# A change to a kernel

A Trainium2 kernel in raw Bass. Each change is traced through the code before it is run; then its result is given, and at the end why.

## The inputs

From the reference program:

~~~python
D_MODEL = 2048
BATCH = 1
SEQ = 256
DEPTH = 2
DEC_BATCH = 8
DEC_SEQ = 4
PAST_LEN = 256
PAGE_SIZE = 128
CONV_CH = D_MODEL // 2
CONV_WIDTH = 3
HEAD_DIM = 128
N_HEADS = (D_MODEL - CONV_CH) // HEAD_DIM
N_KV = 2
GQA = N_HEADS // N_KV
ATT_W = N_HEADS * HEAD_DIM
KV_W = N_KV * HEAD_DIM
CMP_LEN = 32
CMP_STRIDE = 16
SEL_BLOCK = 64
N_SELECT = 8
WINDOW = 512
Q_BLOCK = 128
ROPE_THETA = 10000.0
EPS = 1e-6
NEG = -1e30
FORCE_SCORE = 1e3
N_BRANCH_KV = 4
_IN_SIZES = (CONV_CH, CONV_CH, CONV_CH, CONV_CH, ATT_W, KV_W, KV_W, KV_W, KV_W, KV_W, KV_W, 3 * N_HEADS, ATT_W)
_IN_OFFS = tuple(sum(_IN_SIZES[:i]) for i in range(len(_IN_SIZES) + 1))
N_IN = _IN_OFFS[-1]
kernel_name = 'nsa_shortconv_parallel_hybrid_step'
_drawn_inputs = setup_inputs
def setup_inputs(seed: int = 0) -> dict:
    key = jax.random.key(seed)
    ks = jax.random.split(key, 19)
    n_pages = PAST_LEN // PAGE_SIZE
    n_used = DEC_BATCH * n_pages
    n_pool = n_used + n_used // 4
    wbuf = min(WINDOW, PAST_LEN)
    nrm = lambda k, shape, s: s * jax.random.normal(k, shape, jnp.float32)
    page_table = jax.random.permutation(ks[0], n_pool)[:n_used].reshape(DEC_BATCH, n_pages).astype(jnp.int32)
    return {
        'x_prompt': nrm(ks[1], (BATCH, SEQ, D_MODEL), 1.0),
        'x_sample': nrm(ks[2], (DEC_BATCH, DEC_SEQ, D_MODEL), 1.0),
        'cache_kv': nrm(ks[3], (DEPTH, n_pool, PAGE_SIZE, N_BRANCH_KV, N_KV, HEAD_DIM), 1.0),
        'cache_win': nrm(ks[4], (DEPTH, DEC_BATCH, wbuf, 2, N_KV, HEAD_DIM), 1.0),
        'state_conv': nrm(ks[5], (DEPTH, DEC_BATCH, CONV_WIDTH - 1, CONV_CH), 1.0),
        'page_table': page_table,
        'c_prompt': nrm(ks[6], (BATCH, D_MODEL), 1.0),
        'c_sample': nrm(ks[7], (DEC_BATCH, D_MODEL), 1.0),
        'w_ada': nrm(ks[8], (DEPTH, D_MODEL, 3 * D_MODEL), D_MODEL ** -0.5),
        'b_ada': nrm(ks[9], (DEPTH, 3 * D_MODEL), 0.01),
        'g_pre': 1.0 + nrm(ks[10], (DEPTH, D_MODEL), 0.1),
        'w_in': nrm(ks[11], (DEPTH, D_MODEL, N_IN), D_MODEL ** -0.5),
        'conv_w': nrm(ks[12], (DEPTH, CONV_WIDTH, CONV_CH), CONV_WIDTH ** -0.5),
        'cmp_pe': nrm(ks[13], (DEPTH, 2, CMP_LEN, HEAD_DIM), 0.1),
        'cmp_w1': nrm(ks[14], (DEPTH, 2, CMP_LEN * HEAD_DIM, HEAD_DIM), (CMP_LEN * HEAD_DIM) ** -0.5),
        'cmp_w2': nrm(ks[15], (DEPTH, 2, HEAD_DIM, HEAD_DIM), HEAD_DIM ** -0.5),
        'g_grp': 1.0 + nrm(ks[16], (DEPTH, D_MODEL), 0.1),
        'w_out': nrm(ks[17], (DEPTH, CONV_CH + ATT_W, D_MODEL), D_MODEL ** -0.5),
        'g_post': 1.0 + nrm(ks[18], (DEPTH, D_MODEL), 0.1),
    }
def setup_inputs(seed=0):
    import zlib
    import numpy as np
    out = dict(_drawn_inputs(seed))
    spreads = {}
    factors = {'b_ada': 2.777}
    for name, (base, spread) in spreads.items():
        noise = np.random.default_rng([zlib.crc32(name.encode()), seed]).standard_normal(out[name].shape)
        drawn = base * np.exp(spread * noise) if base else spread * noise
        out[name] = __import__('jax').numpy.asarray(drawn.astype(out[name].dtype))
    for name, factor in factors.items():
        out[name] = (out[name] * factor).astype(out[name].dtype)
    return out
~~~

## The kernel

This version passes the check below. Parts that the changes do not touch are left out, as marked.

~~~python
from contextlib import ExitStack
import concourse.bass as bass
from concourse import mybir
import numpy as np
F32 = mybir.dt.float32
F32R = mybir.dt.float32r
ALU = mybir.AluOpType
ACT = mybir.ActivationFunctionType
AX_X = mybir.AxisListType.X
P = 128
DEPTH, DM, SEQ, NB, TS = 2, 2048, 256, 8, 4
KT = DM // P
NTS = NB * TS
T = SEQ + NTS
PAST, PAGE = 256, 128
NC_CONV, NH, NKV, HD = 1024, 8, 2, 128
GQA = NH // NKV
N_IN = 4 * NC_CONV + NH * HD + 6 * NKV * HD + 3 * NH + NH * HD
COL_Q, COL_KV = 4 * NC_CONV, 4 * NC_CONV + NH * HD
COL_G = COL_KV + 6 * NKV * HD
COL_Z = COL_G + 3 * NH
# ... lines 22 to 27 stand in the diff
CH = 2 * P
N_SELECT, SEL_BLOCK, WINDOW = 8, 64, 512
assert max(-(-SEQ // SEL_BLOCK), N_SELECT) == N_SELECT == max(-(-(PAST + TS) // SEL_BLOCK), N_SELECT)
assert WINDOW > PAST + TS and (NBLK * STRIDE + CMP_LEN - 1) > PAST + TS - 1
C_ID, C_COS, C_SIN, C_TRI = 0, P, P + T, P + 2 * T
# ... lines 33 to 35 left out
C_SUM = C_GM + NG
C_END = C_SUM + ROWS
# ... lines 38 to 62 left out
class Counts:
# ... lines 64 to 74 left out
    def take(self, name, k=1):
        self.n[name] = self.n.get(name, 0) + k
        return self.sems[name], self.value(name)
    def give(self, name, k=1):
        self.n[name] = self.n.get(name, 0) + k
        return self.sems[name], k
    def same(self, name):
        return self.sems[name], self.value(name)
    def ahead(self, name, k=1):
        return self.sems[name], self.value(name) + k
    def skip(self, name, k=1):
        self.n[name] = self.n.get(name, 0) + k
# ... lines 87 to 94 left out
            assert known == d, (name, loop, known, d)
            self.n[name] = before.get(name, 0) + trips * d
PROMPT = {s: (s // 3, s % 3) for s in range(12)}
SAMPLE = {0: (0, 0), 2: (0, 1), 4: (0, 2), 7: (1, 0), 9: (1, 1), 11: (1, 2)}
# ... lines 99 to 106 stand in the diff
y_hi y_hl y_sq ya_ready yb_ready z_t""".split()
def program(nc, per, ins, outs, consts, spill):
    (x_prompt, x_sample, cache_kv, cache_win, state_conv, page_table, c_prompt, c_sample, w_ada, b_ada, g_pre,
     w_in, conv_w, cmp_pe, cmp_w1, cmp_w2, g_grp, w_out, g_post) = ins
    y_p, y_s, kv_p, kv_s, win_p, win_s, conv_p, conv_s = outs
    with ExitStack() as ctx:
        def sb(name, shape, dt=F32):
            return ctx.enter_context(nc.sbuf_tensor(name, shape, dt))
        raw = sb("raw", [P, 2, KT * CH])
        w_hi = sb("w_hi", [P, 2, KT, P], F32R)
        w_lo = sb("w_lo", [P, 2, KT, P], F32R)
        xT = sb("xT", [P, KT * T])
# ... lines 119 to 136 stand in the diff
        vec = sb("vec", [P, 120])
        w2 = sb("w2", [P, 2, P])
        mod = sb("mod", [P, 48, ROWS])
        cHL = sb("cHL", [P, KT, 2 * ROWS], F32R)
        kcT = sb("kcT", [P, (NSEQ + 2) * NBLK])
        cact = sb("cact", [P, 2, (NSEQ + 2) * NBLK])
# ... lines 143 to 148 left out
        sqp = sb("sqp", [P, T])
        rs = sb("rs", [P, T])
        gtok = sb("gtok", [P, 2, NG])
        gsm = sb("gsm", [P, 4, 3])
# ... lines 153 to 168 stand in the diff
        xsrow = X[0:2 * NB, 0:4, :].rearrange("p a b -> p (a b)")
        uorow = X[0:2 + 2 * NB, 0:4, :].rearrange("p a b -> p (a b)")
        ps = [ctx.enter_context(nc.psum_tensor(f"ps{i}", [P, 512], F32)) for i in range(8)]
        proj = [ps[0], ps[1]]
        pmisc, ptr, pS, pSs, pPT, pO = ps[2], ps[3], ps[4], ps[5], ps[6], ps[7]
        pOs = pmisc
        sems = {n: ctx.enter_context(nc.semaphore(n)) for n in SEMS}
        block = ctx.enter_context(nc.Block())
        def apart(eng):
            eng.sem_inc(sems["apart"], 1)
        class Loop:
            def __init__(self, eng, c, name, trips):
                self.eng, self.c, self.name, self.trips = eng, c, name, trips
            def __enter__(self):
                apart(self.eng)
                self.f = self.eng.Fori(0, self.trips)
                i = self.f.__enter__()
                self.before = self.c.enter(self.name, i)
                return i
            def __exit__(self, *a):
                if a[0]:
                    return False
                self.c.leave(self.name, self.before, self.trips)
                return self.f.__exit__(*a)
        @block.sync
        def _(sp):
            c = Counts(sp, sems, per.setdefault("sp", {}))
            sp.dma_start(cst[:, :], consts).then_inc(*c.give("const_in", 16))
            for i in range(2):
                sp.dma_start(raw[:, 0, i * DM:(i + 1) * DM], x_prompt[0, i * P:(i + 1) * P, :]).then_inc(*c.give("x_in", 16))
            sp.dma_start(raw[0:NTS, 1, 0:DM], x_sample.rearrange("b t d -> (b t) d")).then_inc(*c.give("x_in", 16))
            sp.dma_start(raw[0:1, 1, DM:2 * DM], c_prompt).then_inc(*c.give("c_in", 16))
            sp.dma_start(raw[1:ROWS, 1, DM:2 * DM], c_sample).then_inc(*c.give("c_in", 16))
            sp.dma_start(pages[:, :], page_table.rearrange("b (o g) -> o (b g)", o=1)).then_inc(*c.give("const_in", 16))
            sp.wait_ge(*c.same("const_in"))
            def chunk(slot, src):
                sp.wait_ge(*c.take("lo_ready", 2))
# ... lines 206 to 212 stand in the diff
                            "l b t c g d -> (l b t) (c g d)")
                    else:
                        apart(sp)
                        page = sp.value_load(pages[0:1, bass.ds(b * 2 + pg, 1)], min_val=0, max_val=cache_kv.shape[1] - 1)
# ... lines 217 to 223 stand in the diff
                    sp.dma_start(stage[lo:lo + n, 0, 0:P], src[bass.ds(l, 1), :].rearrange(
                        "l (k p) -> (l k) p", p=P)).then_inc(*c.give("vec_in", 16))
                sp.dma_start(stage[96:120, 0, 0:P], conv_w[bass.ds(l, 1)].rearrange(
                    "l i (k p) -> (l i k) p", p=P)).then_inc(*c.give("vec_in", 16))
                sp.dma_start(stage[0:64, 1, 0:P], cmp_pe[bass.ds(l, 1)].rearrange("l i j d -> (l i j) d")).then_inc(
# ... lines 229 to 237 stand in the diff
                    for s in range(2):
                        chunk(s, wcols(w_ada, l, i * 512 + s * CH + 2 * DM))
                for i in range(5):
                    for s in range(2):
                        chunk(s, wcols(w_in, l, COL_Q + (2 * i + s) * CH))
                        if i == 0 and s == 1:
                            sp.wait_ge(*c.same("x_spill"))
# ... lines 245 to 261 stand in the diff
                        for kind, off in enumerate((1, 2, 3, 0)):
                            s = kind % 2
                            chunk(s, wcols(w_in, l, off * NC_CONV + g * 512 + m * CH))
                            if kind < 2:
# ... lines 266 to 280 stand in the diff
            mm, tr = nc.tensor.matmul, nc.tensor.transpose
            pe.wait_ge(*c.take("const_in", 32))
            pe.wait_ge(*c.take("x_in", 48))
            pe.wait_ge(*c.take("mem_set"))
            for k in range(KT):
                b = k % 2
                pe.wait_ge(*c.take(f"bank{b}"))
                for i in range(2):
                    tr(proj[b][:, i * P:(i + 1) * P], raw[:, 0, i * DM + k * P:i * DM + (k + 1) * P], ident)
                tr(proj[b][:, SEQ:T], raw[0:NTS, 1, k * P:(k + 1) * P], ident[0:NTS, 0:NTS]).then_inc(*c.give("x_put"))
            pe.wait_ge(*c.take("misc_got"))
            pe.wait_ge(*c.take("c_done"))
            for k in range(KT):
# ... lines 294 to 299 stand in the diff
                out = proj[s][0:width, 0:T]
                for k in range(KT):
                    mm(out, w_hi[:, s, k, 0:width], h_hi[:, k, :], start=(k == 0), stop=False)
                    mm(out, w_hi[:, s, k, 0:width], h_lo[:, k, :], start=False, stop=False)
                    last = mm(out, w_lo[:, s, k, 0:width], h_hi[:, k, :], start=False, stop=(k == KT - 1))
                last.then_inc(*c.give("tile_done"))
            def mod_tile(s):
                pe.wait_ge(*c.take("lo_ready"))
                for k in range(KT):
                    mm(proj[s][0:2 * ROWS, 0:P], cHL[:, k, :], w_hi[:, s, k, :], start=(k == 0), stop=False)
                    last = mm(proj[s][0:2 * ROWS, 0:P], cHL[:, k, :], w_lo[:, s, k, :], start=False, stop=(k == KT - 1))
                last.then_inc(*c.give("tile_done"))
            def mod_turn(j):
                pe.wait_ge(*c.take("mod_row"))
                last = mm(pmisc[:, j * ROWS:(j + 1) * ROWS], mrow[:, j % 2, :], cst[0:2 * ROWS, C_SUM:C_END],
# ... lines 315 to 327 stand in the diff
                mm(pmisc[:, 0:T], ones[:, :], acc[:, :], start=True, stop=True).then_inc(*c.give("misc_put"))
            def kv_turn(j):
                is_v = (j % 4) // 2
                pe.wait_ge(*c.take("v_ready" if is_v else "kv_done"))
                if j:
                    pe.wait_ge(*c.take("tp_got"))
                src = vtmp[:, j % 2, :] if (j >= 4 and is_v) else kvT[:, (0, 4, 6)[j // 4] + (j % 4), :]
# ... lines 335 to 359 stand in the diff
                    mm(ptr[0:NBLK, 0:P], avc[:, 4 * NBLK:5 * NBLK], w2[:, 1, :], start=True, stop=True).then_inc(
                        *c.give("tp_put"))
                    pe.wait_ge(*c.take("tp_got"))
                if s in KTURN:
                    k_turn(s, 0)
            def k_turn(s, b):
                slot = 2 * (KTURN[s][1]) + b
                pe.wait_ge(*c.take(f"cache{slot}", 32))
                for gg in range(NKV):
                    for pg in range(2):
                        last = tr(ptr[:, (gg * 2 + pg) * P:(gg * 2 + pg + 1) * P], ring[:, slot, pg, gg * P:(gg + 1) * P], ident)
                last.then_inc(*c.give("tp_put"))
            def pe_tasks(s, g):
# ... lines 373 to 397 left out
                if s - 1 in PROMPT:
# ... lines 399 to 401 left out
                    if kind < 2:
                        for i in range(3):
                            last = tr(pPT[:, i * P:(i + 1) * P], pr[:, i * P:(i + 1) * P], ident)
                    else:
                        for i in range(2):
                            last = tr(pPT[0:NBLK, i * P:(i + 1) * P], pr[:, i * NBLK:(i + 1) * NBLK], ident)
# ... lines 408 to 411 left out
                if s in VTURN:
                    pe.wait_ge(*c.take("av_ready"))
                    for q in range(4):
                        last = mm(ptr[0:NBLK, q * P:(q + 1) * P], avc[:, q * NBLK:(q + 1) * NBLK], w2[:, 1, :], start=True, stop=True)
                    last.then_inc(*c.give("tp_put"))
                if s - 3 in SAMPLE:
# ... lines 418 to 421 left out
                    for q in range(4):
                        b, gg = q // 2, q % 2
                        o = pOs[:, q * 16:(q + 1) * 16]
                        if kind < 2:
# ... lines 426 to 429 left out
                            last = mm(o, vtok[0:NTS, kind, 2, gg * P:(gg + 1) * P], sprobT[0:NTS, SEQ + q * 32:SEQ + q * 32 + 16],
                                      start=False, stop=False, skip_group_check=True)
                        else:
                            last = mm(o, vcs[:, q, :], sprobT[0:NBLK, q * 32:q * 32 + 16], start=False, stop=(q == 3),
                                      skip_group_check=True)
                    last.then_inc(*c.give("cache_used" if kind < 2 else "os_put"))
                if s - 1 in SAMPLE:
# ... lines 437 to 440 left out
                    for q in range(4):
                        o = pSs[q * 32:(q + 1) * 32, :]
                        if kind < 2:
                            mm(o[:, 0:SEQ], qs[:, q, :], kwork[:, q, :], start=True, stop=True)
                            last = mm(o[:, SEQ:T], qs[:, q, :], kvT[:, 4 + 2 * kind + q % 2, SEQ:T], start=True, stop=True)
                        else:
                            last = mm(o[:, 0:NBLK], qs[:, q, :], avc[:, (5 + q) * NBLK:(6 + q) * NBLK], start=True, stop=True)
                    last.then_inc(*c.give("ss_put"))
                if s - 2 in SAMPLE:
                    pp, kind = SAMPLE[s - 2]
                    pe.wait_ge(*c.take("ss_p"))
                    if kind < 2:
                        for i in range(2):
                            tr(pSs[:, i * P:(i + 1) * P], sprob[:, i * P:(i + 1) * P], ident)
                        last = tr(pSs[0:NTS, SEQ:SEQ + P], sprob[:, SEQ:T], ident)
                    else:
                        last = tr(pSs[0:NBLK, 0:P], sprob[:, 0:NBLK], ident)
                    last.then_inc(*c.give("pts_put"))
            with Loop(pe, c, "layer", DEPTH) as l:
                pe.wait_ge(*c.take("vec_in", 128))
                pe.wait_ge(*c.take("misc_got"))
                tr(pmisc[:, 0:120], stage[0:120, 0, 0:P], ident[0:120, 0:120])
                tr(pmisc[:, 128:192], stage[0:64, 1, 0:P], ident[0:64, 0:64])
                for k in range(8):
                    last = tr(pmisc[:, 192 + k * 16:208 + k * 16], xsrow[:, k * P:(k + 1) * P], ident[0:16, 0:16])
# ... lines 466 to 473 stand in the diff
                pe.wait_ge(*c.take("h_ready", 4))
                with Loop(pe, c, "q", 2):
                    for s in range(4):
                        tile(s % 2)
# ... lines 478 to 483 left out
                pe.wait_ge(*c.take("tp_got"))
                pe.wait_ge(*c.take("gate_ready"))
                pe.wait_ge(*c.take("misc_got"))
                apart(pe)
                for i in range(2):
                    tr(pmisc[:, i * NG:(i + 1) * NG], cbuf[0:NG, 0, i * P:(i + 1) * P], ident[0:NG, 0:NG])
                gx = ubuf[0:NG, :, :].rearrange("p a b -> p (a b)")
                for p in range(4):
                    last = tr(pmisc[:, 48 + p * NG:48 + (p + 1) * NG], gx[:, p * P:(p + 1) * P], ident[0:NG, 0:NG])
# ... lines 493 to 511 stand in the diff
                    for s in range(16):
                        pe_before(s, g)
                        tile(s % 2)
                        pe_tasks(s, g)
                sum_squares("a_done")
                with Loop(pe, c, "z", 2):
# ... lines 518 to 520 left out
                for half in range(2):
                    for k in range(4):
                        last = tr(ptr[0:2 + 2 * NB, k * P:(k + 1) * P], uo[:, half * 4 + k, :], ident)
# ... lines 524 to 539 left out
        def _(act):
            c = Counts(act, sems, per.setdefault("act", {}))
            fn = nc.scalar.activation
            def copy(out, in_, scale=1.0):
                return fn(out, in_, ACT.Copy, scale=scale)
            def split(k):
                if k % 2 == 0:
                    act.wait_ge(*c.take(f"raw{k // 2 % 2}", 16))
                copy(w_hi[:, k % 2, :, :], rawv[k // 2 % 2][:, :, (k % 2) * P:(k % 2 + 1) * P]).then_inc(*c.give("hi_ready"))
            def rstd(n=DM):
                act.wait_ge(*c.take("misc_put"))
                fn(rs[:, :], pmisc[:, 0:T], ACT.Sqrt, scale=1.0 / n, bias=eps).then_inc(*c.give("misc_got"))
            act.wait_ge(*c.take("c_in", 32))
# ... lines 553 to 559 stand in the diff
            c.skip("bank1", 1 + KT // 2)
            def mod_slots():
                c.skip("misc_put")
                for k in range(4):
                    yield k
# ... lines 565 to 570 stand in the diff
                dst = vtok[:, br - 1, :, :] if keep else stage[:, :, :]
                if not gg and j:
                    act.wait_ge(*c.same("stored"))
                act.wait_ge(*c.take("tp_put"))
                copy(dst[:, 0:2, gg * P:(gg + 1) * P], ptr[:, 0:SEQ].rearrange("p (i d) -> p i d", i=2)).then_inc(*c.give("act_step"))
                copy(dst[0:NTS, 2, gg * P:(gg + 1) * P], ptr[0:NTS, SEQ:SEQ + P]).then_inc(*c.give("tp_got"))
                if gg:
                    act.wait_ge(*c.same("act_step"))
                    act.wait_ge(*c.same("tp_got"))
                    o_p, o_s, n = (kv_p, kv_s, br * 2 + is_v) if br < 2 else (win_p, win_s, is_v)
                    act.dma_start(o_p[bass.ds(l, 1), 0, :, n].rearrange("l (i p) g d -> p (l i) (g d)", p=P),
                                  dst[:, 0:2, :]).then_inc(*c.give("stored", 16))
                    if br < 2:
                        act.dma_start(o_s[bass.ds(l, 1), :, :, n].rearrange("l b t g d -> (l b t) (g d)"),
                                      dst[0:NTS, 2, :]).then_inc(*c.give("stored", 16))
                    else:
                        act.dma_start(o_s[bass.ds(l, 1), :, SEQ - TS:SEQ, n].rearrange("l b t g d -> (l b) t (g d)"),
                                      dst[0:NTS, 2, :]).then_inc(*c.give("stored", 16))
            with Loop(act, c, "layer", DEPTH) as l:
# ... lines 590 to 598 stand in the diff
                        split((k + 1) % 4)
                        if k == 0:
                            act.wait_ge(*c.take("xn"))
                            for kk in range(4):
                                t = i * 4 + kk
                                fn(mix[:, bass.ds(t, 1), 0:SEQ].rearrange("p a t -> p (a t)"),
                                   mix[:, bass.ds(t, 1), 0:SEQ].rearrange("p a t -> p (a t)"), ACT.Identity,
                                   scale=mod[:, bass.ds(t + 16, 1), 0], bias=mod[:, bass.ds(t, 1), 0]).then_inc(*c.give("act_step"))
# ... lines 607 to 614 left out
                for j in range(12):
# ... lines 616 to 623 left out
                    else:
                        dst = kvT[:, 2 + j % 2, :] if j < 4 else vtmp[:, j % 2, :]
                        copy(dst, proj[j % 2][:, 0:T]).then_inc(*c.give("v_ready"))
                        act.wait_ge(*c.same("v_ready"))
                        act.sem_inc(*c.give(f"bank{j % 2}"))
                    if j:
                        turn_out(j - 1, l)
                act.wait_ge(*c.take("tile_done"))
                fn(cbuf[0:NG, 0, :], proj[0][0:NG, 0:T], ACT.Tanh, scale=0.5).then_inc(*c.give("bank0"))
# ... lines 633 to 650 stand in the diff
                    act.wait_ge(*c.take("cmp_h"))
                    fn(gz[:, 0, 0:2 * NBLK], cbuf[:, 1, 0:2 * NBLK], ACT.Tanh, scale=0.5).then_inc(*c.give("cmp_tanh"))
                split(0)
                with Loop(act, c, "turn", 2) as g:
                    for s in range(16):
                        if s == 0:
                            act.wait_ge(*c.take("tp_put"))
                            copy(vcp[:, :], ptr[0:NBLK, 0:P], scale=0.5).then_inc(*c.give("tp_got"))
# ... lines 659 to 742 left out
            for i in range(2):
                act.dma_start(y_p[0, i * P:(i + 1) * P, :], raw[:, 0, i * DM:(i + 1) * DM]).then_inc(*c.give("stored", 16))
            act.dma_start(y_s.rearrange("b t d -> (b t) d"), raw[0:NTS, 1, 0:DM]).then_inc(*c.give("stored", 16))
            act.wait_ge(*c.same("stored"))
        @block.vector
        def _(dve):
            c = Counts(dve, sems, per.setdefault("dve", {}))
            tt, ts, stt, cp = nc.vector.tensor_tensor, nc.vector.tensor_scalar, nc.vector.scalar_tensor_tensor, nc.vector.tensor_copy
            def link(ins):
# ... lines 752 to 760 stand in the diff
                cp(xv[:, k, :], proj[k % 2][:, 0:T]).then_inc(*c.give(f"bank{k % 2}"))
            dve.wait_ge(*c.take("c_tanh"))
            stt(mixf[0:ROWS, 0:DM], mixf[0:ROWS, 0:DM], 1.0, raw[0:ROWS, 1, DM:2 * DM], ALU.add, ALU.mult).then_inc(*c.give("c_done"))
            dve.wait_ge(*c.take("misc_put"))
            cF = gz[:, 0, 0:KT * ROWS].rearrange("p (k r) -> p k r", k=KT)
            ts(cF, pmisc[:, 0:KT * ROWS].rearrange("p (k r) -> p k r", k=KT), 0.5, None, ALU.mult).then_inc(*c.give("misc_got"))
            dve.wait_ge(*c.same("misc_got"))
            link(cp(cHL[:, :, 0:ROWS], cF))
            tt(cHL[:, :, ROWS:2 * ROWS], cF, cHL[:, :, 0:ROWS].bitcast(F32), ALU.subtract).then_inc(*c.give("x_tile", KT))
            dve.wait_ge(*c.same("x_tile"))
            dve.sem_inc(*c.give("lo_ready", 4))
# ... lines 772 to 774 left out
            def split(k, src=None):
                s, r = k % 2, rawv[k // 2 % 2][:, :, (k % 2) * P:(k % 2 + 1) * P]
                dve.wait_ge(*c.take("hi_ready"))
                tt(w_lo[:, s, :, :], r, w_hi[:, s, :, :].bitcast(F32), ALU.subtract).then_inc(*c.give("lo_ready"))
            def mod_slots(i, base):
                for k in range(4):
                    yield k
                    dve.wait_ge(*c.take("tile_done"))
                dve.wait_ge(*c.take("misc_put"))
                j = i * 4 + base
                tt(mod[:, bass.ds(j, 4), :], pmisc[:, 0:4 * ROWS].rearrange("p (k r) -> p k r", k=4),
                   vec[:, bass.ds(j, 4)].unsqueeze(2).to_broadcast([P, 4, ROWS]), ALU.add).then_inc(*c.give("misc_got"))
# ... lines 787 to 803 left out
            def conv_slot(s, g):
# ... lines 805 to 812 left out
                elif kind == 1:
# ... lines 814 to 822 left out
                    for i in range(3):
# ... lines 824 to 827 left out
                        else:
                            stt(cbuf[:, ti, 0:SEQ], u[:, i:i + SEQ], w, cbuf[:, ti, 0:SEQ], ALU.mult, ALU.add).then_inc(
                                *c.give("dve_step"))
                            link(stt(cs, us[:, :, i:i + TS], w, cs, ALU.mult, ALU.add))
                elif kind == 2:
                    dve.wait_ge(*c.take("z_t"))
                    stt(gz[:, ti, :], gz[:, ti, :], 1.0, out, ALU.add, ALU.mult).then_inc(*c.give(bank))
                else:
                    ya = one(mix[:, bass.ds(g * 4 + tile, 1), :])
# ... lines 837 to 851 stand in the diff
                         ALU.add, ALU.mult))
                invert_rs()
                with Loop(dve, c, "ada2", 4) as i:
                    for k in mod_slots(i, 32):
                        if k == 0:
                            m4 = mix[:, bass.ds(i * 4, 4), :]
                            tt(m4, xv[:, bass.ds(i * 4, 4), :], rs[:, :].unsqueeze(1).to_broadcast([P, 4, T]),
                               ALU.mult).then_inc(*c.give("xn"))
# ... lines 860 to 894 left out
                for p in range(4):
                    last = cp(gx[:, p * P:(p + 1) * P].rearrange("p (b r t) -> p b r t", b=2, t=TS),
                              cbuf[0:NG, 0, SEQ + 8 * p:SEQ + 8 * p + 8].rearrange("p (b t) -> p b t", b=2).unsqueeze(2).to_broadcast(
                                  [NG, 2, 16, TS])).then_inc(*c.give("dve_step" if p < 3 else "gate_ready"))
                dve.wait_ge(*c.take("misc_put"))
                cp(gtok[:, :, :], pmisc[:, 0:2 * NG].rearrange("p (i n) -> p i n", i=2)).then_inc(*c.give("dve_step"))
                gm = ubuf[:, 0, 0:4 * NG]
                tt(gm.rearrange("p (q n) -> p q n", q=4), pmisc[:, 48:48 + 4 * NG].rearrange("p (q n) -> p q n", q=4),
                   cst[:, C_GM:C_GM + NG].unsqueeze(1).to_broadcast([P, 4, NG]), ALU.mult).then_inc(*c.give("misc_got"))
# ... lines 904 to 923 stand in the diff
                split(0)
                with Loop(dve, c, "turn", 2) as g:
                    for s in range(16):
                        if s - 5 in (0, 3, 6, 9):
                            dve.wait_ge(*c.take("op_put"))
                            cp(one(mix[:, bass.ds(g * 4 + (8 + (s - 5) // 3), 1), 0:SEQ]), pO[:, 0:SEQ]).then_inc(*c.give("op_got"))
# ... lines 930 to 968 left out
                                nc.vector.tensor_reduce(small[:, 9:10], pS[:, 0:P], AX_X, ALU.max).then_inc(*c.give("dve_step"))
# ... lines 970 to 1035 left out
                    tt(xs, xs, ys, ALU.add).then_inc(*c.give("x_tile", 4))
        @block.gpsimd
        def _(pool):
            c = Counts(pool, sems, per.setdefault("pool", {}))
            tt, cp = nc.gpsimd.tensor_tensor, nc.gpsimd.tensor_copy
            def link(ins):
                ins.then_inc(*c.give("pool_step"))
                pool.wait_ge(*c.same("pool_step"))
            def square(src, done=None):
                link(tt(sqp[:, :], src, src, ALU.mult))
                last = tt(acc[:, :], acc[:, :], sqp[:, :], ALU.add)
# ... lines 1047 to 1059 left out
                    pool.wait_ge(*c.take("x_tile", 4))
                    for k in range(4):
                        square(one(xv[:, bass.ds(i * 4 + k, 1), :]))
                pool.wait_ge(*c.take("x_tile", 4))
# ... lines 1064 to 1066 left out
            pool.wait_ge(*c.ahead("x_tile", KT))
# ... lines 1068 to 1140 left out
def kernel(**inputs):
# ... lines 1142 to 1146 left out
    for final in (False, True):
        nc = bacc.Bacc("TRN2", target_bir_lowering=False, num_devices=1)
        ins = [nc.dram_tensor(n, a.shape, mybir.dt.from_np(a.dtype), kind="ExternalInput").ap() for n, a in arrays.items()]
# ... lines 1150 to 1159 left out
~~~

## The check

Each version is built for the chip and then run in the instruction-level simulator with its race detector on. The run must end, and the outputs must be finite and agree with the reference within bounds. A version can fail by a data race, a semaphore race, a deadlock, NaN or inf, wrong values, a read of memory that it has not written, or a refusal by the build. The simulator fills memory that was never written with NaN and refuses most reads of bytes that still belong to an earlier tile.

## Change 1, to the kernel above

~~~diff
--- before.py
+++ after.py
@@ -22,6 +22,7 @@
 NG = 3 * NH
 CMP_LEN, STRIDE, NBLK = 32, 16, 15
 NSEQ = NB * NKV
+NROW = T // STRIDE + NBLK
 ROWS = 1 + NB
 EPS, NEG = 1e-6, -1e30
 SCALE = float(HD) ** -0.5
@@ -99,8 +100,8 @@
 KTURN = {s: pk for s, pk in SAMPLE.items() if pk[1] < 2}
 VTURN = {s: pk for s, pk in SAMPLE.items() if pk[1] == 2}
 GATE = (1, 2, 0)
-SEMS = """apart a_done act_step av_ready b_done bank0 bank1 c_done c_in c_tanh cache0 cache1 cache2 cache3 cache_used cmp_a
-cmp_h cmp_put cmp_tanh const_in dve_step fin_put gate_ready graw h_hi h_ready h_s hi_ready kc_got kc_put
+SEMS = """crow0 crow1 crow_used w1_in0 w1_in1 w1_used apart a_done act_step av_ready b_done bank0 bank1 c_done c_in c_tanh cache0 cache1 cache2 cache3 cache_used cmp_a
+cmp_h cmp_row cmp_put cmp_tanh const_in dve_step fin_put gate_ready graw h_hi h_ready h_s hi_ready kc_got kc_put
 kv_done lo_ready mem_set misc_got misc_put mod_row op_got op_put os_got os_put pool_step pt_got pt_put pts_got
 pts_put qc_ready qs_ready raw0 raw1 sp_e sp_nm sp_p sp_put sq_free ss_e ss_nm ss_p ss_put ssq_ready stored
 stored2 tile_done tp_got tp_put u_put v_ready v_turn vec_in x_back x_in x_put x_spill x_tile xn y_done y_f
@@ -119,18 +120,12 @@
         h_hi = sb("h_hi", [P, KT, T], F32R)
         h_lo = sb("h_lo", [P, KT, T], F32R)
         mix = sb("mix", [P, KT, T])
-        kvT = sb("kvT", [P, 8, T])
-        vq = sb("vq", [P, 2 * T + 448])
-        vtok = sb("vtok", [P, 2, 3, CH])
+        heads = sb("heads", [P, 8 * T + 2 * T + 448 + 6 * CH])
+        lent = sb("lent", [P, 2 * CMP_LEN // 4 * P + 2048])
         stage = sb("stage", [P, 3, CH])
         cbuf = sb("cbuf", [P, 2, T])
         ubuf = sb("ubuf", [P, 2, 2 + SEQ + NB * (TS + 2)])
         gz = sb("gz", [P, 2, T])
-        X = sb("X", [P, 5, 2 * PAGE])
-        prob = sb("prob", [P, 2, 3 * P])
-        probT = sb("probT", [P, 3 * P])
-        sprob = sb("sprob", [P, T])
-        sprobT = sb("sprobT", [P, 3 * P])
         qs = sb("qs", [P, 4, 32])
         cst = sb("cst", [P, C_END])
         ones = sb("ones", [P, P])
@@ -153,16 +148,27 @@
         mrow = sb("mrow", [2 * ROWS, 2, P])
         small = sb("small", [P, 16])
         pages = sb("pages", [1, NB * 2], mybir.dt.int32)
+        kvf = heads[:, 0:8 * T]
+        kvT = kvf.rearrange("p (k t) -> p k t", t=T)
+        vq = heads[:, 8 * T:10 * T + 448]
+        vtok = heads[:, 10 * T + 448:].rearrange("p (b i d) -> p b i d", b=2, i=3)
+        X = lent[:, 0:8 * PAGE].rearrange("p (a b) -> p a b", a=4)
+        prob = lent[:, 1024:1792].rearrange("p (a b) -> p a b", a=2)
+        sprobT, probT, sprob = lent[:, 1792:2176], lent[:, 2176:2560], lent[:, 2560:2560 + T]
+        mixf = mix[:, :, :].rearrange("p k t -> p (k t)")
         ring = xT[:, 0:4096].rearrange("p (s g d) -> p s g d", s=4, g=2)
         graw = xT[:, 4096:4096 + KT * NG].rearrange("p (k n) -> p k n", k=KT)
         xv = xT[:, :].rearrange("p (k t) -> p k t", k=KT)
-        mixf = mix[:, :, :].rearrange("p k t -> p (k t)")
         rawv = [raw[:, s, :].rearrange("p (k n) -> p k n", k=KT) for s in range(2)]
         w1v = [raw[:, s, :].rearrange("p (j n) -> p j n", j=CMP_LEN) for s in range(2)]
+        past = [mixf[:, 0:17 * 2 * PAGE], heads[:, 0:17 * 2 * PAGE]]
+        past = [a.rearrange("p (q t) -> p q t", t=2 * PAGE) for a in past]
+        w1s = lent[:, 0:2048].rearrange("p (j n) -> p j n", n=P)
+        crow = lent[:, 2048:4096].rearrange("p (s g d) -> p s g d", s=2, g=2)
         vtmp = vq[:, 0:2 * T].rearrange("p (s t) -> p s t", s=2)
         vcur = vq[:, 0:512].rearrange("p (b i d) -> p b i d", b=2, i=2)
         qc = vq[:, 512:1024].rearrange("p (s t) -> p s t", s=2)
-        kwork = X[:, 0:4, :]
+        kwork = X
         ident = cst[:, C_ID:C_ID + P]
         tri = cst[:, C_TRI:C_TRI + P]
         eps = small[:, 15:16]
@@ -206,7 +212,7 @@
                 sp.dma_start(raw[:, slot, :], src).then_inc(*c.give(f"raw{slot}", 16))
             def wcols(w, l, col):
                 return w[bass.ds(l, 1), :, bass.ds(col, CH)].rearrange("l (k p) n -> p (l k) n", p=P)
-            def load_cache(l, b, slot, kind):
+            def load_cache(l, b, slot, kind, sem):
                 for pg in range(2):
                     if kind == "win":
                         src = cache_win[bass.ds(l, 1), bass.ds(b, 1), pg * PAGE:(pg + 1) * PAGE].rearrange(
@@ -217,7 +223,7 @@
                         lo = 0 if kind == "cmp" else 2
                         src = cache_kv[bass.ds(l, 1), bass.ds(page, 1), :, lo:lo + 2].rearrange(
                             "l n t c g d -> (l n t) (c g d)")
-                    sp.dma_start(ring[:, slot, pg, :], src).then_inc(*c.give(f"cache{slot}", 16))
+                    sp.dma_start((crow if kind == "cmp" else ring)[:, slot, pg, :], src).then_inc(*c.give(sem, 16))
             with Loop(sp, c, "layer", DEPTH) as l:
                 for lo, src in ((0, b_ada), (48, g_pre), (64, g_grp), (80, g_post)):
                     n = src.shape[1] // P
@@ -229,9 +235,19 @@
                     *c.give("vec_in", 16))
                 sp.dma_start(xsrow, state_conv[bass.ds(l, 1)].rearrange("l b i n -> (l b i) n")).then_inc(*c.give("vec_in", 16))
                 sp.dma_start(w2[:, :, :], cmp_w2[bass.ds(l, 1)].rearrange("l i k n -> k (l i) n")).then_inc(*c.give("vec_in", 16))
-                with Loop(sp, c, "ada1", 8) as i:
+                with Loop(sp, c, "shift", 4) as i:
                     for s in range(2):
                         chunk(s, wcols(w_ada, l, i * 512 + s * CH))
+                        sp.wait_ge(*c.take("crow_used"))
+                        load_cache(l, i * 2 + s, s, "cmp", f"crow{s}")
+                for t in range(16):
+                    if t % 2 == 0:
+                        chunk(t // 2 % 2, wcols(w_ada, l, DM + t * P))
+                        i, j = t // 8, t % 8 * 4
+                        if t > 2:
+                            sp.wait_ge(*c.take("w1_used"))
+                        sp.dma_start(w1s[:, j % 16:j % 16 + 8, :], cmp_w1[bass.ds(l, 1), i, j * P:(j + 8) * P].rearrange(
+                            "l (j d) n -> d (l j) n", d=P)).then_inc(*c.give(f"w1_in{t // 2 % 2}", 16))
                 sp.wait_ge(*c.take("ssq_ready"))
                 sp.dma_start(spill, xT[:, :]).then_inc(*c.give("x_spill", 16))
                 with Loop(sp, c, "ada2", 4) as i:
@@ -245,17 +261,11 @@
                             sp.wait_ge(*c.take("h_ready", 4))
                             sp.dma_start(graw, w_in[bass.ds(l, 1), :, COL_G:COL_G + NG].rearrange(
                                 "l (k p) n -> p (l k) n", p=P)).then_inc(*c.give("graw", 16))
-                            for b in range(4):
-                                load_cache(l, b, b, "cmp")
                 for s in range(2):
                     sp.wait_ge(*c.take("lo_ready", 2))
                     for j in range(0, CMP_LEN, CMP_LEN // 4):
                         sp.dma_start(w1v[s][:, j:j + CMP_LEN // 4, :], cmp_w1[bass.ds(l, 1), s, j * P:(j + CMP_LEN // 4) * P].rearrange(
                             "l (j d) n -> d (l j) n", d=P)).then_inc(*c.give(f"raw{s}", 16))
-                for b in range(4, 8):
-                    if b % 2 == 0:
-                        sp.wait_ge(*c.take("cache_used"))
-                    load_cache(l, b, b - 4, "cmp")
                 c.skip("lo_ready")
                 with Loop(sp, c, "turn", 2) as g:
                     for m in range(2):
@@ -266,15 +276,16 @@
                                 for bb in range(2):
                                     if bb == 0:
                                         sp.wait_ge(*c.take("cache_used"))
-                                    load_cache(l, g * 4 + m * 2 + bb, 2 * kind + bb, ("slc", "win")[kind])
+                                    load_cache(l, g * 4 + m * 2 + bb, 2 * kind + bb, ("slc", "win")[kind], f"cache{2 * kind + bb}")
                 for i in range(2):
                     for s in range(2):
                         chunk(s, wcols(w_in, l, COL_Z + (2 * i + s) * CH))
-                sp.wait_ge(*c.take("cache_used", 2))
+                sp.wait_ge(*c.ahead("cache_used", 2))
                 sp.dma_start(xT[:, :], spill).then_inc(*c.give("x_back", 16))
                 with Loop(sp, c, "out", 4) as i:
                     for s in range(2):
                         chunk(s, wcols(w_out, l, i * 512 + s * CH))
+                c.skip("w1_used", 2)
         @block.tensor
         def _(pe):
             c = Counts(pe, sems, per.setdefault("pe", {}))
@@ -294,6 +305,8 @@
                 last = tr(pmisc[:, k * ROWS:(k + 1) * ROWS], mixf[0:ROWS, k * P:(k + 1) * P], ident[0:ROWS, 0:ROWS])
             last.then_inc(*c.give("misc_put"))
             c.skip("lo_ready", 4)
+            pe.sem_inc(*c.give("cache_used", 2))
+            pe.sem_inc(*c.give("crow_used", 2))
             def tile(s, width=P):
                 pe.wait_ge(*c.take("lo_ready"))
                 pe.wait_ge(*c.take(f"bank{s}"))
@@ -315,13 +328,44 @@
                           start=True, stop=True)
                 if j == 3:
                     last.then_inc(*c.give("misc_put"))
-            def mod_tiles():
+            def mod_tiles(before_turn=None):
                 pe.wait_ge(*c.take("misc_got"))
                 for j in range(4):
                     mod_tile(j % 2)
+                    if before_turn:
+                        before_turn(j)
                     if j:
                         mod_turn(j - 1)
                 mod_turn(3)
+            def past_turn(j):
+                slot, is_v = j // 2, j % 2
+                if j:
+                    pe.wait_ge(*c.take("tp_got"))
+                if not is_v:
+                    pe.wait_ge(*c.take(f"crow{slot}", 32))
+                for gg in range(NKV):
+                    for pg in range(2):
+                        last = tr(ptr[:, (gg * 2 + pg) * P:(gg * 2 + pg + 1) * P],
+                                  crow[:, slot, pg, is_v * CH + gg * P:is_v * CH + (gg + 1) * P], ident)
+                last.then_inc(*c.give("tp_put"))
+                if is_v:
+                    pe.wait_ge(*c.same("tp_put"))
+                    pe.sem_inc(*c.give("crow_used"))
+            def hidden_part(t):
+                i, j0 = t // 8, t % 8 * 4
+                if t % 2 == 0:
+                    pe.wait_ge(*c.take(f"w1_in{t // 2 % 2}", 16))
+                if t == 8:
+                    pe.wait_ge(*c.take("cmp_h"))
+                for j in range(j0, j0 + 4):
+                    last = mm(pSs[:, 0:17 * NBLK], w1s[:, j % 16, :], past[i][:, :, j:j + 225:STRIDE],
+                              start=(j == 0), stop=(j == CMP_LEN - 1))
+                if t % 8 == 7:
+                    last.then_inc(*c.give("cmp_put"))
+                    pe.wait_ge(*c.same("cmp_put"))
+                    pe.sem_inc(*c.give("w1_used"))
+                elif t % 2:
+                    last.then_inc(*c.give("w1_used"))
             def sum_squares(ready):
                 pe.wait_ge(*c.take(ready))
                 pe.wait_ge(*c.take("misc_got"))
@@ -335,25 +379,6 @@
                 for i in range(2):
                     tr(ptr[:, i * P:(i + 1) * P], src[:, i * P:(i + 1) * P], ident)
                 tr(ptr[0:NTS, SEQ:SEQ + P], src[:, SEQ:T], ident).then_inc(*c.give("tp_put"))
-            def compress_round(rr):
-                for i in range(2):
-                    for b in range(2):
-                        slot = 2 * (rr % 2) + b
-                        if i == 0:
-                            pe.wait_ge(*c.take(f"cache{slot}", 32))
-                        for gg in range(NKV):
-                            for pg in range(2):
-                                last = tr(ptr[:, (gg * 2 + pg) * P:(gg * 2 + pg + 1) * P],
-                                          ring[:, slot, pg, i * CH + gg * P:i * CH + (gg + 1) * P], ident)
-                        last.then_inc(*c.give("tp_put"))
-                        pe.wait_ge(*c.take("tp_got"))
-                    pe.wait_ge(*c.take("cmp_h"))
-                    for j in range(CMP_LEN):
-                        last = mm(pSs[:, 0:5 * NBLK], w1v[i][:, j, :], X[:, :, j:j + 225:STRIDE],
-                                  start=(j == 0), stop=(j == CMP_LEN - 1))
-                    last.then_inc(*c.give("cmp_put"))
-                pe.wait_ge(*c.same("cmp_put"))
-                pe.sem_inc(*c.give("cache_used"))
             def pe_before(s, g):
                 if s == 0:
                     pe.wait_ge(*c.take("v_turn"))
@@ -466,8 +491,11 @@
                 last.then_inc(*c.give("misc_put"))
                 for s in range(2):
                     pe.wait_ge(*c.ahead(f"bank{s}"))
-                with Loop(pe, c, "ada1", 8):
-                    mod_tiles()
+                with Loop(pe, c, "shift", 4):
+                    mod_tiles(past_turn)
+                    pe.wait_ge(*c.take("tp_got"))
+                for q in range(4):
+                    mod_tiles(lambda j: hidden_part(4 * q + j))
                 sum_squares("ssq_ready")
                 with Loop(pe, c, "ada2", 4):
                     mod_tiles()
@@ -493,19 +521,23 @@
                 last.then_inc(*c.give("misc_put"))
                 pe.wait_ge(*c.take("raw0", 16 * 21))
                 pe.wait_ge(*c.take("raw1", 16 * 21))
-                for rr in range(4):
-                    compress_round(rr)
+                pe.wait_ge(*c.take("cmp_h"))
                 for i in range(2):
-                    pe.wait_ge(*c.take("cmp_h"))
                     for j in range(CMP_LEN):
-                        last = mm(pSs[:, 0:2 * NBLK], w1v[i][:, j, :], kvT[:, 2 * i:2 * i + 2, j:j + 225:STRIDE],
+                        at = 2 * i * T + j
+                        last = mm((pSs, pPT)[i][0:NROW, 0:P], kvf[:, at:at + (NROW - 1) * STRIDE + 1:STRIDE], w1v[i][:, j, :],
                                   start=(j == 0), stop=(j == CMP_LEN - 1))
                     last.then_inc(*c.give("cmp_put"))
+                for i in range(2):
+                    pe.wait_ge(*c.take("cmp_row"))
+                    apart(pe)
+                    tr((pSs, pPT)[i][:, 256:256 + NROW], cbuf[0:NROW, i, 0:P], ident[0:NROW, 0:NROW]).then_inc(
+                        *c.give("cmp_put"))
                 c.skip("lo_ready", 4)
                 c.skip("raw0", 16 * 14)
                 c.skip("raw1", 16 * 14)
+                pe.wait_ge(*c.take("cmp_h", 2))
                 pe.wait_ge(*c.take("cmp_a"))
-                pe.wait_ge(*c.ahead("cmp_h"))
                 mm(pSs[:, 0:(NSEQ + 2) * NBLK], w2[:, 0, :], cact[:, 0, :], start=True, stop=True).then_inc(*c.give("kc_put"))
                 pe.wait_ge(*c.take("kc_got"))
                 with Loop(pe, c, "turn", 2) as g:
@@ -553,7 +585,6 @@
             fn(mixf[0:ROWS, 0:DM], raw[0:ROWS, 1, DM:2 * DM], ACT.Tanh, scale=0.5).then_inc(*c.give("c_tanh"))
             act.wait_ge(*c.take("mem_set"))
             act.sem_inc(*c.give("sp_e"))
-            c.skip("cmp_h")
             c.skip("misc_put")
             c.skip("misc_got", 2)
             c.skip("bank0", 1 + KT // 2)
@@ -565,6 +596,10 @@
                     act.wait_ge(*c.take("tile_done"))
                     copy(mrow[:, k % 2, :], proj[k % 2][0:2 * ROWS, 0:P]).then_inc(*c.give("mod_row"))
                 c.skip("misc_got")
+            def past_turned(i, j):
+                act.wait_ge(*c.take("tp_put"))
+                copy(past[j % 2][:, bass.ds(i * 4 + j // 2 * 2, 2), :], ptr[:, :].rearrange("p (g t) -> p g t", g=2)).then_inc(
+                    *c.give("tp_got"))
             def turn_out(j, l):
                 br, is_v, gg = j // 4, j % 4 // 2, j % 2
                 keep = is_v and br
@@ -590,9 +625,19 @@
                 c.skip("misc_put")
                 c.skip("misc_got")
                 split(0)
-                with Loop(act, c, "ada1", 8):
+                act.wait_ge(*c.take("x_tile", KT))
+                with Loop(act, c, "shift", 4) as i:
                     for k in mod_slots():
                         split((k + 1) % 4)
+                        if k:
+                            past_turned(i, k - 1)
+                    past_turned(i, 3)
+                for q in range(4):
+                    for k in mod_slots():
+                        split((k + 1) % 4)
+                    if q % 2:
+                        act.wait_ge(*c.take("cmp_h"))
+                        fn(gz[:, 0, 0:NSEQ * NBLK], cbuf[:, 1, 0:NSEQ * NBLK], ACT.Tanh, scale=0.5).then_inc(*c.give("cmp_tanh"))
                 rstd()
                 with Loop(act, c, "ada2", 4) as i:
                     for k in mod_slots():
@@ -633,18 +678,6 @@
                 turn_out(11, l)
                 c.skip("misc_put")
                 c.skip("misc_got")
-                first = True
-                for rr in range(4):
-                    for i in range(2):
-                        for b in range(2):
-                            act.wait_ge(*c.take("tp_put"))
-                            if b == 0 and not first:
-                                act.wait_ge(*c.take("cmp_put"))
-                            first = False
-                            copy(X[:, 2 * b:2 * b + 2, :], ptr[:, :].rearrange("p (g t) -> p g t", g=2)).then_inc(*c.give("tp_got"))
-                        act.wait_ge(*c.take("cmp_h"))
-                        fn(gz[:, 0, 0:4 * NBLK], cbuf[:, 1, 0:4 * NBLK], ACT.Tanh, scale=0.5).then_inc(*c.give("cmp_tanh"))
-                c.skip("cmp_put", 3)
                 c.skip("raw0", 64)
                 c.skip("raw1", 64)
                 for i in range(2):
@@ -752,9 +785,10 @@
                 ins.then_inc(*c.give("dve_step"))
                 dve.wait_ge(*c.same("dve_step"))
             nc.vector.memset(ones[:, :], 1.0).then_inc(*c.give("bank0"))
-            nc.vector.memset(X[:, 4, :], 0.0).then_inc(*c.give("bank1"))
+            for i in range(2):
+                nc.vector.memset(past[i][:, 16, :], 0.0).then_inc(*c.give("dve_step" if i else "bank1"))
             nc.vector.memset(eps, EPS).then_inc(*c.give("misc_got"))
-            nc.vector.memset(qs[:, :, :], 0.0).then_inc(*c.give("cmp_h"))
+            nc.vector.memset(qs[:, :, :], 0.0).then_inc(*c.give("dve_step"))
             nc.vector.memset(small[:, 0:15], 0.0).then_inc(*c.give("mem_set"))
             for k in range(KT):
                 dve.wait_ge(*c.take("x_put"))
@@ -837,15 +871,32 @@
                     stt(ya, out, 0.5, cbuf[:, ti, :], ALU.mult, ALU.mult).then_inc(*c.give(bank))
                     dve.wait_ge(*c.same(bank))
                     tt(ya, ya, gz[:, ti, :], ALU.mult).then_inc(*c.give("ya_ready"))
+            def hidden(i, n, dst, at=0):
+                dve.wait_ge(*c.take("cmp_put"))
+                if at == 0:
+                    link(cp(small[:, 12 + i:13 + i], pSs[:, (NSEQ * NBLK + 2 * i):(NSEQ * NBLK + 2 * i + 1)]))
+                src, got = pSs[:, 0:n], cbuf[:, 1, 0:n]
+                if at:
+                    src = (pSs, pPT)[i][:, at:at + 2 * T // STRIDE].rearrange("p (g n) -> p g n", g=2)[:, :, 0:NBLK]
+                    got = got.rearrange("p (g n) -> p g n", g=2)
+                ts(got, src, small[:, 12 + i:13 + i], None, ALU.add).then_inc(*c.give("cmp_h"))
+                dve.wait_ge(*c.take("cmp_tanh"))
+                link(stt(dst, gz[:, 0, 0:n], 1.0, cbuf[:, 1, 0:n], ALU.add, ALU.mult))
             with Loop(dve, c, "layer", DEPTH) as l:
                 dve.wait_ge(*c.take("misc_put"))
                 link(cp(vec[:, :], pmisc[:, 0:120]))
-                link(cp(X[:, 4, 0:64], pmisc[:, 128:192]))
+                for i in range(2):
+                    link(cp(past[i][:, 16, 0:64], pmisc[:, 128:192]))
                 cp(stT[:, :, :], pmisc[:, 192:320].rearrange("p (k r) -> p k r", k=8)).then_inc(*c.give("misc_got"))
                 split(0)
-                with Loop(dve, c, "ada1", 8) as i:
+                with Loop(dve, c, "shift", 4) as i:
                     for k in mod_slots(i, 0):
                         split((k + 1) % 4)
+                for q in range(4):
+                    for k in mod_slots(0, 16 + 4 * q):
+                        split((k + 1) % 4)
+                    if q % 2:
+                        hidden(q // 2, NSEQ * NBLK, cact[:, q // 2, 0:NSEQ * NBLK])
                 dve.wait_ge(*c.same("misc_got"))
                 c.skip("misc_put")
                 link(stt(mod[:, 16:32, :], mod[:, 16:32, :], 1.0, vec[:, 48:64].unsqueeze(2).to_broadcast([P, 16, ROWS]),
@@ -904,20 +955,12 @@
                 dve.wait_ge(*c.same("misc_got"))
                 link(nc.vector.tensor_reduce(gsm[:, :, :], gm.rearrange("p (q h b) -> p q b h", q=4, b=3), AX_X, ALU.add))
                 link(nc.vector.memset(ubuf[:, :, 0:2], 0.0))
-                def hidden(i, n, dst, bias=False):
+                for i in range(2):
                     dve.wait_ge(*c.take("cmp_put"))
-                    if bias:
-                        link(cp(small[:, 12 + i:13 + i], pSs[:, 4 * NBLK + 2 * i:4 * NBLK + 2 * i + 1]))
-                    ts(cbuf[:, 1, 0:n], pSs[:, 0:n], small[:, 12 + i:13 + i], None, ALU.add).then_inc(*c.give("cmp_h"))
-                    dve.wait_ge(*c.take("cmp_tanh"))
-                    link(stt(dst, gz[:, 0, 0:n], 1.0, cbuf[:, 1, 0:n], ALU.add, ALU.mult))
-                for rr in range(4):
-                    for i in range(2):
-                        hidden(i, 4 * NBLK, cact[:, i, rr * 4 * NBLK:(rr + 1) * 4 * NBLK], rr == 0)
+                    dve.sem_inc(*c.give("lo_ready", 2))
+                    cp(cbuf[0:NROW, i, 0:P], (pSs, pPT)[i][0:NROW, 0:P]).then_inc(*c.give("cmp_row"))
                 for i in range(2):
-                    hidden(i, 2 * NBLK, cact[:, i, NSEQ * NBLK:(NSEQ + 2) * NBLK])
-                    nc.vector.memset(small[:, 14:15], 0.0).then_inc(*c.give("lo_ready", 2))
-                    dve.wait_ge(*c.same("lo_ready"))
+                    hidden(i, 2 * NBLK, cact[:, i, NSEQ * NBLK:(NSEQ + 2) * NBLK], 256)
                 nc.vector.memset(small[:, 14:15], 0.0).then_inc(*c.give("cmp_a"))
                 dve.wait_ge(*c.take("kc_put"))
                 ts(kcT[:, :], pSs[:, 0:(NSEQ + 2) * NBLK], 0.5, None, ALU.mult).then_inc(*c.give("kc_got"))
~~~

### Trace

1. Hunks in diff order.
   - `NROW = T // STRIDE + NBLK` = 288/16 + 15 = 33.
   - Semaphores added: `crow0`, `crow1`, `crow_used`, `w1_in0`, `w1_in1`, `w1_used`, `cmp_row`.
   - SBUF: `kvT`, `vq` and `vtok` become views of `heads`; `X`, `prob`, `probT`, `sprob` and `sprobT` become views of `lent`. New views are `kvf`, `past`, `w1s` and `crow`.
   - SP: cmp pages go to `crow` in a `shift` loop. `cmp_w1` goes to `w1s` during 16 scale tiles. The old cmp loads go.
   - PE: `past_turn` (ptr), `hidden_part` (pSs), `compress_round` removed. The prompt compression writes rows into pSs/pPT, which are then transposed from `cbuf`.
   - ACT: `past_turned`, tanh moved, old round loop removed.
   - DVE: memsets, `hidden` moved and given `at`, `cp` of rows into `cbuf`.

2. Do the views fit?
   - `heads` holds 2304 + 576 + 448 + 1536 = 4864 floats. `past[1]` takes 17·256 = 4352.
   - `mixf` holds 4608, also enough.
   - `lent` holds 2·8·128 + 2048 = 4096. `crow` is 2048:4096, `w1s` is 0:2048, and `sprob` ends at 2848. All fit.

3. `crow` handshake.
   - PE starts with `pe.sem_inc(*c.give("crow_used", 2))`. SP load n takes count n+1.
   - Loads 0 and 1 go at once. Load 2 (slot 0 again) needs 3, given after `past_turn(1)`, whose `sem_inc` follows `pe.wait_ge(*c.same("tp_put"))`. The last load, 7, needs 8, given at iteration 2, j=3.
   - In layer 1, load 0 needs 9, already met. The preceding `chunk` wait on `lo_ready` places it after layer 0's output projection began splitting, hence after the attention. This closes.

4. `w1s` handshake.
   - t=0 fills slots 0..7, t=2 fills 8..15, t=4 refills 0..7 and waits for `w1_used` 1.
   - PE gives that on the last matmul of t=1, having read j=0..7. The Trainium skill (TensorE page) says matmuls complete in program order, so one increment covers both parts.
   - Given: t=1,3,...,15, which is 8. Taken: t=4,...,14, which is 6, plus `c.skip("w1_used", 2)`. Balanced.
   - w1s slots 0..7 overlay `xsrow`. Its PE reads precede `misc_put`, and the `lo_ready` counts SP needs lie after the four `shift` iterations.

5. Can the `shift` loop deadlock?
   - PE: tile j, `past_turn(j)`, `mod_turn(j-1)`. `past_turn(1)` needs `tp_got` 1, given by ACT at k=1 in `past_turned(i, 0)` before ACT waits for tile 1.
   - At j=3, ACT copies mrow 3 and then runs `past_turned(i, 3)`. PE finishes `mod_turn(3)` and takes the fourth `tp_got`. No cycle.
   - Indices: `past[j % 2][:, i*4 + j//2*2 : +2]`, so sequence b·2+g lands in its own row, K in `past[0]`, V in `past[1]`.

6. Who writes `past[i][:, 16, :]` before the first read?
   - The memsets cover 256 columns, then `link(cp(past[i][:, 16, 0:64], ...))` puts the positional data there. Bias columns are 240 and 242, whose windows begin at 0 and 32. These are the right ones.
   - In layer 1, columns 64:256 hold older finite data feeding only unused outputs.
   - The layer-1 copy into `past[1]` lands on heads 4096:4160, which is `vtok[:, 1, 0, 0:64]`, the source of layer 0's window V store. Does a wait on `stored` precede it? The ACT lines after the turn loop are left out, so this stays undecided.

7. Sample hidden stage.
   - PE t=7 gives `cmp_put` 1. DVE copies the bias, links, and its `ts` gives `cmp_h` 1. PE t=8 waits for that before restarting pSs.
   - ACT tanh waits `cmp_h`; DVE waits `cmp_tanh`. gz and cbuf are protected between the two halves.
   - 17·15 = 255 fp32 columns fit in one bank.

8. Prompt compression, indices.
   - Stationary slice `kvf[:, at:at + 513:16]`, at = 2·i·288 + j, gives 33 columns. Head 0 is rows 0..14. Head 1 begins at 288/16 = row 18, ending at 32.
   - The largest column is 576 + 31 + 512 = 1119, inside kvT.
   - After the transpose, `[:, 256:292]` split into 2×18 and cut to 15 reads 256..270 and 274..288. All of these are among the 33 written columns.

9. Counts of `cmp_put` in layer 0.
   - PE gives: 1 (t=7), 2 (t=15), 3 and 4 (row matmuls, i=0,1), 5 (transpose i=0), 6 (transpose i=1).
   - DVE takes: 1 and 2 in the sample stage, 3 and 4 in the `cp` loop, 5 in `hidden(0, ..., 256)`, 6 in `hidden(1, ..., 256)`. The totals agree.

10. Buffers of that exchange. DVE writes `cp(cbuf[0:NROW, i, 0:P], ...)`, so i=0 uses `cbuf[:, 0]` and i=1 uses `cbuf[:, 1]`. PE reads `cbuf[0:NROW, i, 0:P]` in each transpose after `pe.wait_ge(*c.take("cmp_row"))`.
   - `hidden` writes `got = cbuf[:, 1, 0:n]`, always index 1, whichever i it serves. For `hidden(0, 30, ..., 256)` that is `cbuf[:, 1, 0:30]`.
   - Overlap: partitions 0..32, columns 0..29 of `cbuf[:, 1]` are the source of the i=1 transpose. Is that transpose finished before the `ts` writes?

11. Following the order. `hidden(0)` waits only for `cmp_put` 5, the i=0 transpose. With `at` = 256 the `if at == 0` link is skipped, so `ts(got, src, ...)` comes next.
   - The i=1 transpose gives 6, which DVE takes only in `hidden(1)`.
   - PE can issue it only after `cmp_row` 2, on DVE's second `cp`. The i=0 transpose needs just `cmp_row` 1, so 5 may already stand when that `cp` ends. DVE then goes straight to the `ts` as PE begins its read.
   - Could another wait order them? Between the second `cp` and the `ts`, DVE executes only that `cmp_put` wait. PE's `apart` increments a semaphore no DVE line takes here. The TensorE's in-order completion gives transpose 1 after transpose 0, which does not help a waiter on transpose 0. So the write and the read are unordered.

12. The same `ts` also overwrites bytes of the second `cp` on DVE without a wait on `cmp_row` 2. The Trainium skill's VectorE page says the DRAIN is no data-visibility fence. Its measured case is read-after-write, so this is secondary.

13. Banks there: matmuls of i=1 write pPT while DVE reads pSs. The i=0 transpose writes pSs after `cmp_row` 1. `hidden(0)` reads pSs while PE writes pPT. No bank conflict.

14. `cache_used`: 2 initial gives plus 8 per layer. SP takes 8 in the turns, and `c.ahead("cache_used", 2)` waits for 10. Layer 1 begins at 9. Consistent.

15. Weighing. The handshakes of `crow`, `w1s`, `tp_got` and the counters hold, so a hang is unlikely. The `vtok` store of step 6 is undecided and would arise only in layer 1. The clash of step 11 occurs in layer 0 on every schedule, as no semaphore orders DVE's write of `cbuf[:, 1, 0:30]` after PE's transpose of `cbuf[0:33, 1, 0:128]`. The forecast is a data race on `cbuf`, reported before output values are compared.

Verdict before the run: it fails with a data race (chance of passing: 5 in 100).

### Result

The version failed with a data race.

~~~text
RaceCondition: Single-core race (core 0)
WRITE(cbuf) without proper synchronization with prior op WRITE(cbuf) which is DVE instruction #203, but this WRITE is only synchronized with DVE instructions through #202.
Prior Instruction I-7526 : DVE TensorCopy out=[dt.float32@cbuf_set+288:[[576, 33], [1, 128]]] in=[dt.float32@ps6_set:[[512, 33], [1, 128]]]  update:S[cmp_row]++1
Current Instruction I-7528 : DVE TensorScalarPtr wait:S[cmp_put]>=R[DVE_tmp_7463] out=[dt.float32@cbuf_set+288:[[576, 128], [1, 30]]] in=[dt.float32@ps5_set+256:[[512, 128], [18, 2], [1, 15]], dt.float32@small_set+12:[[16, 128], [1, 1]]] op0=AluOpType.add reverse0=False op1=AluOpType.bypass reverse1=False apply_transpose=False is_tensor_scalar_addr=False is_scalar_tensor_tensor=False is_tensor_tensor_scan=False negate_second_output=False  update:S[cmp_h]++1
~~~

## Trying a fix

Steps 11 and 12 found it: I-7528, the `ts` to `cbuf[:, 1, 0:30]` in `hidden`, is synchronized only through #202, while `cp` I-7526 is #203. A wait for both transposes covers writer and reader. Step 6 leaves it undecided whether a wait follows the `vtok` store; one is added.

~~~diff
--- before.py
+++ after.py
@@ -677,4 +677,5 @@
                 fn(cbuf[0:NG, 0, :], proj[0][0:NG, 0:T], ACT.Tanh, scale=0.5).then_inc(*c.give("bank0"))
                 turn_out(11, l)
+                act.wait_ge(*c.same("stored"))
                 c.skip("misc_put")
                 c.skip("misc_got")
@@ -961,4 +962,6 @@
                     cp(cbuf[0:NROW, i, 0:P], (pSs, pPT)[i][0:NROW, 0:P]).then_inc(*c.give("cmp_row"))
                 for i in range(2):
+                    if i == 0:
+                        dve.wait_ge(*c.ahead("cmp_put", 2))
                     hidden(i, 2 * NBLK, cact[:, i, NSEQ * NBLK:(NSEQ + 2) * NBLK], 256)
                 nc.vector.memset(small[:, 14:15], 0.0).then_inc(*c.give("cmp_a"))
~~~

In layer 0 the new wait asks for `cmp_put` 6. The second transpose gives it after taking `cmp_row` 2, so both the `cp` and the transpose precede the `ts`. PE needs no `cmp_h` between the two transposes, so no cycle arises. Neither wait changes a count, and the stores behind `stored` finish on their own. The remaining risk is a later fault in the overlays of `heads`, `lent` and `mix`, which this race hid. Chance of passing: 72 in 100.

The patched version passed the check.

The pass confirms that `c.ahead("cmp_put", 2)` orders the `ts` after the second copy and its transpose; the patched version was not run on a chip. That wait cures the fault and gives up the overlap of `hidden(0)` with the second transpose. The `stored` wait guesses at left-out lines and adds order no run tested alone, so its need is unproven.

## Why change 1 failed

The deciding rule comes from the message: a later DVE write to the same bytes needs a wait or an explicit drain that covers the earlier DVE write. Before the change nothing was staged in `cbuf[:, 1]` here; only `hidden` wrote it, and its `cmp_tanh` wait and its `link` came before the next write.

Whether a chip would mix up the two DVE writes is not settled by these runs. The PE read is harmful in principle, since the Trainium skill's overview page calls unsynchronised concurrent access a real hazard.

The trace in hindsight. Steps 10 and 12 decided it: they found that `got` is always `cbuf[:, 1]` and that the `ts` overwrites the second `cp` without a wait on `cmp_row` 2.

Step 12, "so this is secondary", is false: that pair of DVE writes is what the message names. Step 15 accordingly rests its forecast on "The clash of step 11", the PE read, which the message does not name. That overlap is real in the code, but no run reports it; the patched version orders both.

Step 6 rested on left-out lines for the `stored` wait. The patched version adds one, so its pass does not tell whether a wait was missing.

The `crow_used`, `w1_used`, `cmp_put` and `cache_used` counts of steps 3, 4, 9 and 14 recompute correctly. Step 4's clause that the `lo_ready` counts SP needs "lie after the four `shift` iterations" is false: in layer 0 the chunk at t=0 needs 18, which is the initial 4 plus 14 splits, and the 14th split falls in the first slot of the fourth iteration. Its conclusion still holds, because DVE takes `misc_put` before the layer's first split.

To carry over. When a change stages data in a scratch row that a shared helper also writes, check each helper write against both the staging write on the same engine and its reader elsewhere; a wait for an earlier transpose's increment covers that transpose and what is ordered before it, not the copy or the transpose that comes after.
